# A change to a kernel

A Trainium2 kernel in Tile. Each change is traced through the code before it is run; then its result is given, and at the end why.

## The inputs

From the reference program:

~~~python
D_MODEL = 1024
BATCH = 1
SEQ = 256
DEPTH = 1
DEC_BATCH = 1
DEC_SEQ = 1024
PAST_LEN = 256
GRID_W = 64
MIX_WIDTH = D_MODEL
CONV_WIDTH = MIX_WIDTH // 2
SSD_WIDTH = MIX_WIDTH - CONV_WIDTH
SSD_HEAD_DIM = 64
SSD_HEADS = SSD_WIDTH // SSD_HEAD_DIM
SSD_GROUPS = 2
HEADS_PER_GROUP = SSD_HEADS // SSD_GROUPS
D_STATE = 128
CHUNK = 128
KSIZE = 3
D_FF = 2816
N_MOD = 6
EPS = 1e-6
SSD_CONV_CH = SSD_WIDTH + 2 * SSD_GROUPS * D_STATE
D_IN_PROJ = 3 * CONV_WIDTH + 2 * SSD_WIDTH + 2 * SSD_GROUPS * D_STATE + 2 * SSD_HEADS
kernel_name = "hybrid_shortconv_ssd_convffn_diffusion_step"
_drawn_inputs = setup_inputs
def setup_inputs(seed: int = 0) -> dict:
    key = jax.random.key(seed)
    ks = jax.random.split(key, 32)
    f32 = jnp.float32
    nrm = lambda k, shp, s: jax.random.normal(k, shp, f32) * s
    dt0 = jnp.exp(jax.random.uniform(ks[14], (DEPTH, 2, SSD_HEADS), f32, np.log(1e-3), np.log(1e-1)))
    return {
        "x_prompt": nrm(ks[0], (BATCH, SEQ, D_MODEL), 1.0),
        "x_sample": nrm(ks[1], (DEC_BATCH, DEC_SEQ, D_MODEL), 1.0),
        "state_ssd_fwd": nrm(ks[2], (DEC_BATCH, DEPTH, SSD_HEADS, SSD_HEAD_DIM, D_STATE), 0.5),
        "state_ssd_bwd": nrm(ks[3], (DEC_BATCH, DEPTH, SSD_HEADS, SSD_HEAD_DIM, D_STATE), 0.5),
        "c": nrm(ks[4], (DEC_BATCH, D_MODEL), 1.0),
        "c_ctx": nrm(ks[5], (D_MODEL,), 1.0),
        "g_norm1": 1.0 + nrm(ks[6], (DEPTH, D_MODEL), 0.02),
        "g_norm2": 1.0 + nrm(ks[7], (DEPTH, D_MODEL), 0.02),
        "w_ada": nrm(ks[8], (DEPTH, D_MODEL, N_MOD * D_MODEL), 0.5 * D_MODEL ** -0.5),
        "b_ada": nrm(ks[9], (DEPTH, N_MOD * D_MODEL), 0.02),
        "w_in": nrm(ks[10], (DEPTH, D_MODEL, D_IN_PROJ), D_MODEL ** -0.5),
        "w_conv_short": nrm(ks[11], (DEPTH, KSIZE, CONV_WIDTH), KSIZE ** -0.5),
        "w_conv_ssd": nrm(ks[12], (DEPTH, KSIZE, SSD_CONV_CH), KSIZE ** -0.5),
        "b_conv_ssd": nrm(ks[13], (DEPTH, SSD_CONV_CH), 0.02),
        "dt_bias": jnp.log(jnp.expm1(dt0)),
        "a_log": jnp.log(jax.random.uniform(ks[15], (DEPTH, 2, SSD_HEADS), f32, 1.0, 16.0)),
        "d_skip": 1.0 + nrm(ks[16], (DEPTH, SSD_HEADS), 0.1),
        "g_ssd_norm": 1.0 + nrm(ks[17], (DEPTH, SSD_WIDTH), 0.02),
        "w_out": nrm(ks[18], (DEPTH, MIX_WIDTH, D_MODEL), MIX_WIDTH ** -0.5),
        "w_up": nrm(ks[19], (DEPTH, D_MODEL, 2 * D_FF), D_MODEL ** -0.5),
        "w_ffn_conv": nrm(ks[20], (DEPTH, KSIZE, KSIZE, 2 * D_FF), KSIZE ** -1.0),
        "b_ffn_conv": nrm(ks[21], (DEPTH, 2 * D_FF), 0.02),
        "w_down": nrm(ks[22], (DEPTH, D_FF, D_MODEL), D_FF ** -0.5),
        "g_final": 1.0 + nrm(ks[23], (D_MODEL,), 0.02),
    }
def setup_inputs(seed=0):
    import zlib
    import numpy as np
    out = dict(_drawn_inputs(seed))
    spreads = {}
    factors = {'g_norm2': 8.0, 'd_skip': 3.871, 'g_ssd_norm': 8.0, 'b_ffn_conv': 8.0, 'g_final': 2.9}
    for name, (base, spread) in spreads.items():
        noise = np.random.default_rng([zlib.crc32(name.encode()), seed]).standard_normal(out[name].shape)
        drawn = base * np.exp(spread * noise) if base else spread * noise
        out[name] = __import__('jax').numpy.asarray(drawn.astype(out[name].dtype))
    for name, factor in factors.items():
        out[name] = (out[name] * factor).astype(out[name].dtype)
    return out
~~~

## The kernel

This version passes the check below. Parts that the changes do not touch are left out, as marked.

~~~python
import numpy as np
import concourse.bass as bass
import concourse.tile as tile
from concourse import mybir
F32 = mybir.dt.float32
F32R = mybir.dt.float32r
AF = mybir.ActivationFunctionType
ALU = mybir.AluOpType
PSUM = bass.MemoryType.PSUM
DRAM = bass.MemoryType.DRAM
P = 128
D = 1024
KT = D // P
TP, TS = 256, 1024
TT = TP + TS
L = 128
NH = 8
HD = 64
N_IN = 24
N_FF = 22
GW = 64
EPS = 1e-6
TA = TP + 7 * GW
TB = TT - TA
OA = TP + 6 * GW
OB = TT - OA
GROUPS = [4, 4, 4, 4, 3, 3]
N_LOOP = 2
N_BOUND = 4
_SM = [("g1", 8), ("g2", 8), ("gf", 8), ("wcs", 12), ("wcx", 24), ("bcx", 8), ("dsk", 4),
       ("gsd", 4), ("wff", 44 * 9), ("bff", 44), ("bada", 48), ("cc", 16)]
def _sm_offsets():
    out, o = {}, 0
    for n, w in _SM:
        out[n] = (o, o + w)
        o += w
    return out, o
SMO, SMW = _sm_offsets()
class Norm:
    pass
def body(nc, tc, A):
    cnt = [0]
    def T(pool, shape, tag, bufs, dt=F32):
# ... lines 44 to 49 stand in the diff
        g.__exit__(None, None, None)
    act = nc.scalar.activation
    V = nc.vector
    dma = nc.sync.dma_start
    def tt(out, a, b, op, eng=None):
        (eng or V).tensor_tensor(out=out, in0=a, in1=b, op=op)
    def stt(out, a, s, b, op0, op1):
        V.scalar_tensor_tensor(out=out, in0=a, scalar=s, in1=b, op0=op0, op1=op1)
    def ts(out, a, s1, s2, op0, op1):
        V.tensor_scalar(out=out, in0=a, scalar1=s1, scalar2=s2, op0=op0, op1=op1)
    g_dr, dr = open_pool("dr", space=DRAM)
    g_con, con = open_pool("con")
    g_wst, wst = open_pool("wst")
    sm = T(con, [P, SMW], "sm", 1)
    wff0, wff1 = SMO["wff"]
    dma(sm[:, wff1:], A["sm"][:, wff1:])
    dma(sm[:, 0:wff0], A["sm"][:, 0:wff0])
    def smv(n):
        a, b = SMO[n]
        return sm[:, a:b]
    cst = T(con, [P, 128 + 40], "cst", 1)
    dma(cst, A["cst"][:, : 128 + 40])
# ... lines 72 to 74 left out
    dma(rows, A["rows"])
    ones = T(con, [P, P], "ones", 1)
    V.memset(ones, 1.0)
    epsc = T(con, [P, 1], "epsc", 1)
    V.memset(epsc, EPS)
    arow = T(con, [40, 1], "arow", 1)
    act(arow, rows[:, 0:1], AF.Exp)
    ts(arow, arow, -1.0, None, ALU.mult, ALU.bypass)
    sc = T(con, [P, KT, 32], "sc", 1)
    V.memset(sc, 0.0)
    act(sc[:, :, 0:2], smv("cc").rearrange("p (k v) -> p k v", v=2), AF.Silu)
    mod = T(con, [P, 48, 2], "mod", 1)
# ... lines 87 to 93 stand in the diff
    def pacc():
        return T(ps, [P, 1024], "acc", 2)
    def pst():
        return T(ps, [P, 512], "yp", 1)
    def psa():
        return T(ps, [P, 512], "sa", 3)
    def wload(src, lo_eng, raw=None):
        if raw is None:
            raw = T(wst, [P, KT, P], "raw", 2)
        dma(raw, src)
        hi = T(wst, [P, KT, P], "whi", 3, F32R)
        act(hi, raw, AF.Copy)
# ... lines 106 to 120 stand in the diff
        pt = [psa(), psa()]
        for k in range(KT):
            w = wt()
            dma(w, A["w_ada"][k * P:(k + 1) * P, (cc - 2) * 1024:(cc - 1) * 1024])
            q = 32 * (k % 4)
            for i in range(2):
                nc.tensor.matmul(pt[i][q:q + 32, :], sc[:, k, :], w[:, i * 512:(i + 1) * 512],
                                 start=k < 4, stop=k >= 4, skip_group_check=True,
                                 tile_position=(0, q))
        for i in range(2):
            s = T(cv, [P, 1024], "cv", 4)
            act(s[:, 0:512], pt[i], AF.Copy)
            tp = psa()
            for b in range(4):
                nc.tensor.transpose(tp[:, b * P:(b + 1) * P], s[:, b * P:(b + 1) * P], ident)
            b0 = cc * 8 + i * 4
            V.tensor_reduce(out=mod[:, b0:b0 + 4, :],
                            in_=tp.rearrange("p (b g v) -> p b v g", b=4, g=4)[:, :, 0:2, :],
                            axis=mybir.AxisListType.X, op=ALU.add)
            tt(mod[:, b0:b0 + 4, :], mod[:, b0:b0 + 4, :],
               smv("bada")[:, b0:b0 + 4].unsqueeze(2).broadcast_to([P, 4, 2]), ALU.add)
    def make_aff(i, blk, g):
        stt(aff[:, i], mod[:, blk * 8:(blk + 1) * 8, :], 1.0,
            smv(g).unsqueeze(2).broadcast_to([P, KT, 2]), ALU.add, ALU.mult)
    def col(blk, k, v):
        return mod[:, blk * 8 + k, v:v + 1]
    def after(a, b):
        tc.add_manual_dep(a.ins, b.ins.name, mybir.DependencyInfo(
            mybir.DependencyClass.NoSync, mybir.DependencyReason.DATA), reason="table order")
    def lnexp_table(prev):
        t = nc.scalar.preload_act_table_set("natural_log_exp_and_others")
        after(t, prev)
        return t
    def rstd(out, acc_ap, n, psf, width, prev, behind=None):
        tab = lnexp_table(prev)
        for a in range(0, n, 512):
            b = min(n, a + 512)
            pp = psf()
            mm = nc.tensor.matmul(pp[:, 0:b - a], ones, acc_ap[:, a:b], start=True, stop=True)
            if behind is not None:
                after(mm, behind)
            ln = act(out[:, a:b], pp[:, 0:b - a], AF.Ln, scale=1.0 / width, bias=epsc)
            after(ln, tab)
        return act(out, out, AF.Exp, scale=-0.5)
    xT = A["xT"]
    xp = [T(cv, [P, 4, TP], "xl", 2) for _ in range(2)]
# ... lines 167 to 177 left out
    xs = [T(nrm, [P, TS], "x", 8) for _ in range(KT)]
    pr_s = [psa(), psa()]
    for k in range(KT):
        dma(xs[k], xT[:, k, TP:TT])
        q = T(cv, [P, TS], "cv", 4)
        sq = act(q, xs[k], AF.Square)
# ... lines 184 to 186 left out
        if k < 6:
            tt(q, q, qe, ALU.add)
        for i in range(2):
            nc.tensor.matmul(pr_s[i], ones, q[:, i * 512:(i + 1) * 512], start=k == 1, stop=k == KT - 1)
    tab = lnexp_table(sq)
    rp = T(cv, [P, TP], "cv", 4)
    rs = T(cv, [P, TS], "cv", 4)
    for r, a, b, src in ((rp, 0, TP, pr_p[:, 0:TP]), (rs, 0, 512, pr_s[0]), (rs, 512, TS, pr_s[1])):
        after(act(r[:, a:b], src, AF.Ln, scale=1.0 / D, bias=epsc), tab)
        act(r[:, a:b], r[:, a:b], AF.Exp, scale=-0.5)
    for q in range(2):
        tt(xp[q], xp[q], rp.unsqueeze(1).broadcast_to([P, 4, TP]), ALU.mult)
    wdt = T(sd, [P, 640], "toks", 1)[:, 0:KT * 32].rearrange("p (k r) -> p k r", r=32)
    dma(wdt, A["w_dt"])
    hp_hi = [T(sd, [P, 4, TP], "bc", 4, F32R) for _ in range(2)]
    hp_lo = [T(sd, [P, 4, TP], "bc", 4, F32R) for _ in range(2)]
    hs_hi, hs_lo = [], []
# ... lines 204 to 216 stand in the diff
        tp = pst()
        for b in range(2):
            nc.tensor.transpose(tp[:, b * P:(b + 1) * P], s[:, b * P:(b + 1) * P], ident)
        V.tensor_reduce(out=modv[:, 0:2, k],
                        in_=tp[:, 0:2 * P].rearrange("p (b g v) -> p b v g", b=2, g=4)[:, :, 0:2, :],
                        axis=mybir.AxisListType.X, op=ALU.add)
        tt(modv[:, 0:2, k], modv[:, 0:2, k], badav[:, 0:2, k].unsqueeze(2).broadcast_to([P, 2, 2]),
           ALU.add)
        ts(aff[:, 0, k], modv[:, 1, k], 1.0, smv("g1")[:, k:k + 1], ALU.add, ALU.mult)
    def dtmm(pd, ks, h, n):
        for k in ks:
# ... lines 228 to 234 left out
    pd_s = [psa(), psa()]
    ada_block(0)
    for k in range(KT):
        raw = T(wst, [P, N_LOOP, P], "raw", 2)
        dma(raw, A["w_l"][k])
        wh = T(wst, [P, N_LOOP, P], "whi", 3, F32R)
        act(wh, raw, AF.Copy)
        wl = T(wst, [P, N_LOOP, P], "wlo", 3, F32R)
# ... lines 243 to 247 left out
        hi = T(hsp, [P, TS], "h", 16, F32R)
        act(hi, x, AF.Identity, scale=aff[:, 0, k, 1:2], bias=col(0, k, 1))
        ts(x, x, aff[:, 0, k, 1:2], col(0, k, 1), ALU.mult, ALU.add)
        lo = T(hsp, [P, TS], "h", 16, F32R)
# ... lines 252 to 254 left out
        if k == 0:
            pps = [[pp[:, 0:512], pp[:, 512:1024]] for pp in (pacc(), pacc())]
        for t, pp in enumerate(pps):
            for n, (wt, ht) in enumerate(((wh, hi), (wh, lo), (wl, hi))):
                for i in range(2):
                    nc.tensor.matmul(pp[i], wt[:, t, :], ht[:, i * 512:(i + 1) * 512],
                                     start=k == 0 and n == 0, stop=k == KT - 1 and n == 2)
        q, i = k // 4, k % 4
        act(hp_hi[q][:, i], xp[q][:, i], AF.Identity, scale=aff[:, 0, k, 0:1], bias=col(0, k, 0))
        ts(xp[q][:, i], xp[q][:, i], aff[:, 0, k, 0:1], col(0, k, 0), ALU.mult, ALU.add)
        if i == 3:
            dtmm(pd_s, range(k - 3, k + 1), lambda k: xs[k], TS)
            tt(hp_lo[q], xp[q], hp_hi[q].bitcast(F32), ALU.subtract, nc.gpsimd)
    class S:
        pass
    sets = []
    for name, t0, n, v in (("p", 0, TP, 0), ("s", TP, TS, 1)):
        s = S()
        s.name, s.t0, s.T, s.v, s.nc, s.n = name, t0, n, v, n // L, 0
        s.chunks = [(a, min(a + 512, n)) for a in range(0, n, 512)]
        s.csd = T(dr, [2, 2, 4, n], f"csd{name}", 1)
        s.sbd = T(dr, [s.nc, P, 512], f"sbd{name}", 1)
# ... lines 277 to 282 stand in the diff
        s.n += 1
        wh, wl = wload(A["w_in"][m], lo_eng, T(nrm, [P, KT, P], "x", 8) if s.name == "p" else None)
        pp = psa() if s.name == "p" and s.n <= 2 else pacc()
        outs = []
        for a, b in s.chunks:
            outs.append((pp[:, a:b], (lambda k, a=a, b=b: s.hi(k)[:, a:b]),
                         (lambda k, a=a, b=b: s.lo(k)[:, a:b])))
        ends = mm3(outs, wh, wl, KT)
        mid_mm[0] = ends[KT // 2 - 1]
        last_mm.append(ends[-1])
        return pp[:, 0:s.T]
    def conv1d_sb(out, u, w, n):
        stt(out[:, 1:n], u[:, 0:n - 1], w[0], out[:, 1:n], ALU.mult, ALU.add)
        stt(out[:, 0:n - 1], u[:, 1:n], w[2], out[:, 0:n - 1], ALU.mult, ALU.add)
    def xbc(s, i, out, lo_eng):
        w = [smv("wcx")[:, i * 3 + t:i * 3 + t + 1] for t in range(3)]
        b = smv("bcx")[:, i:i + 1]
        if s.name == "s" and i < N_LOOP:
            u = pps[i]
            for c in range(2):
                act(out[:, c * 512:(c + 1) * 512], u[c], AF.Identity, scale=w[1], bias=b)
            stt(out[:, 1:513], u[0], w[0], out[:, 1:513], ALU.mult, ALU.add)
            stt(out[:, 513:TS], u[1][:, 0:511], w[0], out[:, 513:TS], ALU.mult, ALU.add)
            stt(out[:, 0:511], u[0][:, 1:512], w[2], out[:, 0:511], ALU.mult, ALU.add)
            stt(out[:, 511:TS - 1], u[1], w[2], out[:, 511:TS - 1], ALU.mult, ALU.add)
        else:
            pp = proj(s, 16 + i, lo_eng)
            act(out, pp, AF.Identity, scale=w[1], bias=b)
            conv1d_sb(out, pp, w, s.T)
        if s.name == "s":
            act(out, out, AF.Silu)
# ... lines 314 to 321 stand in the diff
        p1 = proj(s, j, lo_eng)
        u = T(cv, [P, n], "cv", 4)
        act(u, p1, AF.Copy)
        yield
        p2 = proj(s, 8 + j, lo_eng)
        tt(u, p2, u, ALU.mult)
        v = T(cv, [P, n], "cv", 4)
        act(v, u, AF.Copy, scale=w[1])
        conv1d_sb(v, u, w, n)
        yield
        p3 = proj(s, 4 + j, lo_eng)
        tt(v, p3, v, ALU.mult)
        hi = T(cv, [P, n], "xl", 2, F32R)
        act(hi, v, AF.Copy)
        lo = T(cv, [P, n], "xl", 2, F32R)
        tt(lo, v, hi.bitcast(F32), ALU.subtract)
        dma(oad[j, 0, :, s.t0:s.t0 + n], hi.bitcast(F32))
        dma(oad[j, 1, :, s.t0:s.t0 + n], lo.bitcast(F32))
        yield
    def dtcopy(s, pd):
        d4 = T(wst, [P, s.T], "raw", 2) if s.name == "s" else T(cv, [P, s.T], "cv", 4)
# ... lines 343 to 345 left out
    def dtstage(s, d4, behind):
        n = s.T
        v = T(cv, [40, n], "cv", 4)
        for a, b in s.chunks:
            p2 = psa()
            mm = nc.tensor.matmul(p2[0:40, 0:b - a], sel, d4[:, a:b], start=True, stop=True)
# ... lines 352 to 354 left out
        tab = lnexp_table(vi)
# ... lines 356 to 364 left out
        act(w, lw, AF.Exp, scale=-1.0)
# ... lines 366 to 393 left out
    def dttok(s, v, e2, ce):
        s.tok = T(sd, [P, s.nc, 2, 40], f"tok{s.name}", 1)
        for c0 in range(0, s.nc, 4):
            cn = min(4, s.nc - c0)
            tp = psa()
            for c in range(cn):
                for i, src in enumerate((v, e2)):
                    o = (c * 2 + i) * 40
                    mm = nc.tensor.transpose(tp[:, o:o + 40], src[:, (c0 + c) * L:(c0 + c + 1) * L],
                                             ident[0:40, 0:40])
                    if c0 == c == i == 0:
                        after(mm, last_mm[-1])
            act(s.tok[:, c0:c0 + cn].rearrange("p c i r -> p (c i r)"), tp[:, 0:cn * 80], AF.Copy)
        dg = T(cv, [40, 8, 40], "cv", 4)
        for i in range(s.nc):
            V.tensor_scalar(out=dg[:, i, :], in0=ident[0:40, 0:40], scalar1=ce[:, i:i + 1],
                            scalar2=None, op0=ALU.mult)
        pdx = psa()
        nc.tensor.matmul(pdx[:, 0:s.nc * 40], ones[0:40, :],
                         dg[:, 0:s.nc].rearrange("p c r -> p (c r)"), start=True, stop=True)
        s.dec = T(sd, [P, s.nc, 40], f"dec{s.name}", 1)
        act(s.dec.rearrange("p c r -> p (c r)"), pdx[:, 0:s.nc * 40], AF.Exp)
    sw = [None]
    def tok_major(s, c, want_raw, r0):
        cl = slice(c * L, (c + 1) * L)
        xt = psa()
        for j in range(4):
            nc.tensor.transpose(xt[:, j * P:(j + 1) * P], s.X[j][:, cl], ident)
        bt = psa()
        for g in range(2):
# ... lines 424 to 435 stand in the diff
        ad = psa()
        for g in range(2):
            nc.tensor.matmul(ad[:, g * 256:(g + 1) * 256], btok[:, g, :],
                             xd[:, g * 256:(g + 1) * 256], start=True, stop=True)
        new = T(sw[0], [P, 512], tag, 3 if tag == "sb" else 3)
        if st is None:
            act(new, ad, AF.Copy)
        else:
            tt(new.rearrange("p (h q) -> p h q", q=HD), st.rearrange("p (h q) -> p h q", q=HD),
               s.dec[:, c, r0:r0 + 8].unsqueeze(2).broadcast_to([P, NH, HD]), ALU.mult)
            tt(new, ad, new, ALU.add)
        return new
    def ssd_pass1(s):
        st = [None]
        def step(c):
            if st[0] is not None:
                dma(s.sbd[c], st[0])
            if c > 0 or s.name == "p":
                btok, xd, _ = tok_major(s, c, False, 32)
                st[0] = state_step(s, c, st[0], btok, xd, 32, "sb")
            if c == 0 and s.name == "p":
                dma(A["o_stb"], st[0])
        if s.name == "s":
            st[0] = T(sw[0], [P, 512], "sb", 3)
            dma(st[0], A["st"][:, 1])
        return [lambda c=c: step(c) for c in range(s.nc - 1, -1, -1)]
    def ssd_pass2(s, fill):
# ... lines 463 to 466 left out
        def front(c):
            cl = slice(c * L, (c + 1) * L)
# ... lines 469 to 483 left out
        def prep(u, g):
# ... lines 485 to 490 left out
            for a in range(2):
                for h in range(4):
                    r = 32 * a + 4 * g + h
                    act(wm[:, a * 4 + h, :], wm[:, a * 4 + h, :], AF.Exp,
                        bias=s.tok[:, u.c, 0, r:r + 1])
# ... lines 496 to 501 left out
        def output(u, g, behind):
            wm, csb = u.wm[g]
            if g == 0:
                u.yp = T(ps, [P, 4, L], "yp", 1)
            for hh in range(4):
                h = 4 * g + hh
                o = u.yp[64 * (h % 2):64 * (h % 2) + 64, h // 2, :]
                mms = [(u.xtok, wm[:, hh, :])]
                if u.sf is not None:
                    mms.append((u.sf, csb[:, hh, :]))
                if u.sb is not None:
                    mms.append((u.sb, csb[:, 4 + hh, :]))
                for i, (lt, rr) in enumerate(mms):
                    mm = nc.tensor.matmul(o, lt[:, h * HD:(h + 1) * HD], rr, start=i == 0,
                                          stop=i == len(mms) - 1, tile_position=(0, 64 * (h % 2)))
                    if behind is not None and hh == i == 0:
                        after(mm, behind)
            for j in range(2 * g, 2 * g + 2):
                stt(s.X[j][:, u.cl], s.X[j][:, u.cl], smv("dsk")[:, j:j + 1], u.yp[:, j, :],
                    ALU.mult, ALU.add)
        u = front(0)
        us = [(u, 0), (u, 1)]
# ... lines 524 to 530 stand in the diff
                us.append((u, i % 2))
                prep(*us[-1])
        if s.name == "p":
            dma(A["o_stf"], sf[0])
    PV, PG = nc.vector, nc.gpsimd
    SP.hi = lambda k: hp_hi[k // 4][:, k % 4]
    SP.lo = lambda k: hp_lo[k // 4][:, k % 4]
    xall = T(xy, [P, 4, TP], "xp", 1)
    bcall = T(sd, [P, 4, TP], "bcp", 1)
    SP.X = [xall[:, i] for i in range(4)]
    bcp = [bcall[:, i] for i in range(4)]
# ... lines 542 to 548 stand in the diff
    for i in range(8):
        xbc(SP, i, (SP.X + bcp)[i], PG if i % 3 else PV)
        if i == 5:
            pd_p = [psa()]
            dtmm(pd_p, range(KT), lambda k: xp[k // 4][:, k % 4], TP)
# ... lines 554 to 559 stand in the diff
            dts = dtstage(SP, d4_p, silu)
    for j in range(4):
        for _ in outa(SP, j, PG):
# ... lines 563 to 581 stand in the diff
        for j in range(4):
            zproj(SS, j, PG)
            yield
# ... lines 585 to 678 stand in the diff
            if k == 0:
                st.acc = T(nt, [P, TA], "nacc", 1)[:, 0:n]
                act(st.acc, x, AF.Square)
            else:
                q = T(nt, [P, TA], "nq", 2)[:, 0:n]
                st.sq = act(q, x, AF.Square)
                tt(st.acc, st.acc, q, ALU.add)
        def fin():
            st.r = T(nt, [P, TA], "nr", 1)[:, 0:n]
            rstd(st.r, st.acc, n, pdn, D, st.sq)
        return [lambda k=k: step(k) for k in range(KT)] + [fin]
    def norm2_steps(t0, n, parts, alloc, done):
        st = Norm()
        def step(k):
            t = T(nt, [P, TA], "nq", 2)[:, 0:n]
            tt(t, x1[k][:, t0:t0 + n], st.r, ALU.mult)
            hi, lo = alloc(k, 0), alloc(k, 1)
            for c, a, b, v in parts:
                act(hi[:, a:b], t[:, a:b], AF.Identity, scale=aff[:, 1, k, v:v + 1], bias=col(3, k, v))
                ts(t[:, a:b], t[:, a:b], aff[:, 1, k, v:v + 1], col(3, k, v), ALU.mult, ALU.add)
# ... lines 699 to 713 stand in the diff
    def norm2_b_steps():
        def alloc(k, i):
            return T(nt, [P, TB], "nh", 2, F32R)
        def done(k, hi, lo):
            dma(h2d[k, 0], hi.bitcast(F32))
            dma(h2d[k, 1], lo.bitcast(F32))
        return norm2_steps(TA, TB, [(0, 0, TB, 1)], alloc, done)
    def up(blk, m, h2s):
        wh, wl = wload(A["w_up"][m], PG)
        pp = pacc2()
        parts = PARTS_A if blk == 0 else PARTS_B
        outs = []
        for c, a, b, v in parts:
            outs.append((pp[:, c:c + b - a], (lambda k, a=a, b=b: h2s[k][0][:, a:b]),
                         (lambda k, a=a, b=b: h2s[k][1][:, a:b])))
        mm3(outs, wh, wl, KT)
        w = [smv("wff")[:, m * 9 + t:m * 9 + t + 1] for t in range(9)]
        bias = smv("bff")[:, m:m + 1]
        cc = T(ff, [P, 768], "cc", 4)
        def tap(o, u, t):
            stt(o, u, w[t], o, ALU.mult, ALU.add)
# ... lines 735 to 767 left out
    NO = OA
    assert OA == OB == 640
    def up_pair(blk, gi, j, h2s, between):
# ... lines 771 to 776 left out
        if gi % 2 == 0:
            hi, lo = [T(yb, [P, NO], "yb", 8, F32R) for _ in range(2)]
        else:
            hi, lo = [T(ff, [P, NO], "g2", 8, F32R) for _ in range(2)]
# ... lines 781 to 784 left out
    def down(blk, gi, gs, ms):
        nj = GROUPS[gi]
        j0 = sum(GROUPS[:gi])
        t0 = 0 if blk == 0 else OA
        for m in ms:
# ... lines 790 to 792 left out
            wh = T(ff, [P, 4, P], "dhi", 2, F32R)[:, 0:nj]
            act(wh, raw, AF.Copy)
            wl = T(ff, [P, 4, P], "dlo", 2, F32R)[:, 0:nj]
            tt(wl, raw, wh.bitcast(F32), ALU.subtract, PG)
            for a, b, v in DPARTS[blk]:
                o = pdn()[:, 0:b - a]
                mm3([(o, (lambda k: gs[k][0][:, a:b]), (lambda k: gs[k][1][:, a:b]))], wh, wl, nj)
                xx = x1[m][:, t0 + a:t0 + b]
                stt(xx, o, col(5, m, v), xx, ALU.mult, ALU.add)
    def final_steps(t0, n):
        st = Norm()
        def step(k):
            t = T(nt, [P, TA], "nq", 2)[:, 0:n]
            stt(t, x1[k][:, t0:t0 + n], smv("gf")[:, k:k + 1], st.r, ALU.mult, ALU.mult)
            dma(A["o_y"][k, :, t0:t0 + n], t)
        return stat_steps(t0, n, st) + [lambda k=k: step(k) for k in range(KT)]
    def down_last(gi, gs):
        nj = GROUPS[gi]
        j0 = sum(GROUPS[:gi])
        assert 2 * nj <= KT
        ws = []
        for m in range(0, KT, 2):
            raw = T(wst, [P, KT, P], "raw", 2)
            for i in range(2):
                off = (j0 * KT + (m + i) * nj) * P * P
                dma(raw[:, i * nj:(i + 1) * nj],
                    A["w_down"][off:off + nj * P * P].rearrange("(p j c) -> p j c", p=P, j=nj))
            if m < 6:
                wh = T(wst, [P, KT, P], "whi", 3, F32R)
                wl = T(wst, [P, KT, P], "wlo", 3, F32R)
                act(wh[:, 0:2 * nj], raw[:, 0:2 * nj], AF.Copy)
                tt(wl[:, 0:2 * nj], raw[:, 0:2 * nj], wh[:, 0:2 * nj].bitcast(F32), ALU.subtract, PG)
                ws += [(wh[:, i * nj:(i + 1) * nj], wl[:, i * nj:(i + 1) * nj]) for i in range(2)]
# ... lines 826 to 834 stand in the diff
            last = b == NO
            t0, n = OA + a, b - a
            qs, us = [], {}
            for m in range(KT):
                pp = pacc2()[:, 0:n]
# ... lines 840 to 849 stand in the diff
                else:
                    tt(qs[0], qs[0], q, ALU.add)
            tab = None if last else lnexp_table(sq)
            pr = pdn()[:, 0:n]
            for i, q in enumerate(qs):
                nc.tensor.matmul(pr, ones, q, start=i == 0, stop=i == len(qs) - 1)
            r = T(nt, [P, TA], "nr", 1)[:, 0:n]
            ln = act(r, pr, AF.Ln, scale=1.0 / D, bias=epsc)
            if tab is not None:
                after(ln, tab)
            act(r, r, AF.Exp, scale=-0.5)
            for k in range(KT):
                if k in us:
                    t = us[k]
                    tt(t, t, r, ALU.mult, PG)
                else:
                    t = T(yb, [P, NO], "yb", 8)[:, 0:n]
                    stt(t, x1[k][:, t0:t0 + n], smv("gf")[:, k:k + 1], r, ALU.mult, ALU.mult)
                (nc.scalar if last and k % 2 else nc.sync).dma_start(A["o_y"][k, :, t0:t0 + n], t)
    prev = None
    for blk in range(2):
        steps = norm2_b_steps() if blk == 0 else final_steps(0, OA)
        if blk == 0:
            hh = [h2[k] for k in range(KT)]
# ... lines 874 to 881 stand in the diff
        for gi, nj in enumerate(GROUPS):
            cur, j0 = [], sum(GROUPS[:gi])
            late = 4 if blk == 1 and gi == len(GROUPS) - 1 else 1
            left = list(range(0 if gi else N_BOUND, KT))
            def some(slot):
                if prev is not None:
                    todo = KT if gi else KT - N_BOUND
                    n = -((late - todo) * max(slot - 1, 0) // (2 * nj - 1))
                    if slot == 2 * nj:
                        n = todo
                    ms = [left.pop(0) for _ in range(n - (todo - len(left)))]
                    down(*((blk, gi - 1) if gi else (0, len(GROUPS) - 1)), prev, ms)
            for i in range(nj):
                cur.append(up_pair(blk, gi, j0 + i, hh, lambda: some(2 * i + 1)))
                some(2 * i + 2)
                if gi >= 1 and steps:
                    steps.pop(0)()
            prev = cur
        assert not steps
        if blk == 0:
# ... lines 902 to 908 stand in the diff
    a = {k: np.ascontiguousarray(np.asarray(v)) for k, v in inp.items()}
    f = np.float32
    def chan(v):
        return v.reshape(-1, P).T
    x = np.concatenate([a["x_prompt"][0], a["x_sample"][0]], axis=0)
    out = {"xT": x.T.reshape(KT, P, TT).transpose(1, 0, 2)}
    w_in = a["w_in"][0]
    out["w_in"] = w_in[:, :N_IN * P].reshape(KT, P, N_IN, P).transpose(2, 1, 0, 3)
    w_dt = np.zeros((P, KT, 32), f)
# ... lines 918 to 920 left out
    out["w_ad1"] = w_ada[:, :2 * D].reshape(2, 4, P, 2, KT, P).transpose(4, 0, 2, 1, 3, 5)
    out["w_ada"] = w_ada[:, 2 * D:]
    out["w_l"] = w_in[:, 16 * P:(16 + N_LOOP) * P].reshape(KT, P, N_LOOP, P)
    out["w_out"] = np.roll(a["w_out"][0].reshape(KT, P, KT, P), -4, axis=0).transpose(2, 1, 0, 3)
# ... lines 925 to 927 left out
    for nj in GROUPS:
        blocks.append(wd[j0:j0 + nj].transpose(2, 1, 0, 3).reshape(-1))
        j0 += nj
    out["w_down"] = np.concatenate(blocks)
    sm = {
# ... lines 933 to 963 left out
def kernel(**inputs):
# ... lines 965 to 968 left out
    arrays, A = {}, {}
    for n, v in lay.items():
        arrays[f"in_{n}"] = v
        A[n] = nc.dram_tensor(f"in_{n}", v.shape, mybir.dt.from_np(v.dtype), kind="ExternalInput").ap()
    for n, shape in _OUT:
        A[n] = nc.dram_tensor(f"out_{n}", shape, F32, kind="ExternalOutput").ap()
# ... lines 975 to 981 left out
~~~

## The check

Each version is built for the chip and then run in the instruction-level simulator with its race detector on. The run must end, and the outputs must be finite and agree with the reference within bounds. A version can fail by a data race, a semaphore race, a deadlock, NaN or inf, wrong values, a read of memory that it has not written, or a refusal by the build. The simulator fills memory that was never written with NaN and refuses most reads of bytes that still belong to an earlier tile. Tile gives a tile its slot at its first write; tiles of one tag take their slots in the order in which the code first writes them, while other ready work may be reordered; a deadlock over slots is found when the kernel is built.

## Change 1, to the kernel above

~~~diff
--- before.py
+++ after.py
@@ -44,6 +44,8 @@
         cnt[0] += 1
         return pool.tile(list(shape), dt, tag=tag, bufs=bufs, name=f"{tag}_{cnt[0]}")
     def open_pool(name, side="left", **kw):
+        if "space" not in kw:
+            kw["reuse_waits"] = "tile"
         g = tc.tile_pool(name=name, bufs=1, side=side, **kw)
         return g, g.__enter__()
     def close_pool(g):
@@ -87,7 +89,7 @@
     aff = T(con, [P, 2, KT, 2], "aff", 1)
     g_hs, hsp = open_pool("hsp", side="right")
     g_cv, cv = open_pool("cv", side="right")
-    g_xy, xy = open_pool("xy", side="right")
+    g_xy, xy = open_pool("xy")
     g_sd, sd = open_pool("sd")
     g_nrm, nrm = open_pool("nrm")
     g_ps, ps = open_pool("ps1", space=PSUM)
@@ -106,15 +108,16 @@
         lo = T(wst, [P, KT, P], "wlo", 3, F32R)
         tt(lo, raw, hi.bitcast(F32), ALU.subtract, lo_eng)
         return hi, lo
-    def mm3(outs, wh, wl, n):
+    def mm3(outs, wh, wl, ks):
         mms = []
-        for k in range(n):
+        ks = list(range(ks)) if isinstance(ks, int) else ks
+        for k in ks:
             for o, rh, rl in outs:
-                nc.tensor.matmul(o, wh[:, k, :], rh(k), start=k == 0, stop=False)
+                nc.tensor.matmul(o, wh[:, k, :], rh(k), start=k == ks[0], stop=False)
             for o, rh, rl in outs:
                 nc.tensor.matmul(o, wh[:, k, :], rl(k), start=False, stop=False)
             for o, rh, rl in outs:
-                mm = nc.tensor.matmul(o, wl[:, k, :], rh(k), start=False, stop=k == n - 1)
+                mm = nc.tensor.matmul(o, wl[:, k, :], rh(k), start=False, stop=k == ks[-1])
             mms.append(mm)
         return mms
     def ada(cc, wt):
@@ -204,13 +207,13 @@
     modv = mod.rearrange("p (b k) v -> p b k v", k=KT)
     badav = smv("bada").rearrange("p (b k) -> p b k", k=KT)
     def ada_block(k):
-        wa = [T(xy, [P, 4, 2 * P], "xs", 4) for _ in range(2)]
+        wa = T(xy, [P, 2, 4, 2 * P], "xs", 2)
         for i in range(2):
-            dma(wa[i], A["w_ad1"][k, i])
+            dma(wa[:, i], A["w_ad1"][k, i])
         pm = psa()
         for j in range(KT):
             q = 32 * (j % 4)
-            nc.tensor.matmul(pm[q:q + 32, 0:2 * P], sc[:, j, :], wa[j // 4][:, j % 4, :],
+            nc.tensor.matmul(pm[q:q + 32, 0:2 * P], sc[:, j, :], wa[:, j // 4, j % 4, :],
                              start=j < 4, stop=j >= 4, skip_group_check=True, tile_position=(0, q))
         s = T(cv, [P, 2 * P], "cv", 4)
         act(s, pm[:, 0:2 * P], AF.Copy)
@@ -277,6 +280,7 @@
         sets.append(s)
     SP, SS = sets
     oad = T(dr, [4, 2, P, TT], "oad", 1)
+    yd = T(dr, [4, 2, P, TT], "yd", 1)
     zd = T(dr, [4, P, TT], "zd", 1)
     last_mm, mid_mm = [], [None]
     def proj(s, m, lo_eng):
@@ -314,8 +318,8 @@
     def zproj(s, j, lo_eng):
         pp = proj(s, 12 + j, lo_eng)
         z = T(cv, [P, s.T], "xl", 2)
-        act(z, pp, AF.Copy)
-        nc.scalar.dma_start(zd[j, :, s.t0:s.t0 + s.T], z)
+        s.zact = act(z, pp, AF.Silu)
+        dma(zd[j, :, s.t0:s.t0 + s.T], z)
     def outa(s, j, lo_eng):
         n = s.T
         w = [smv("wcs")[:, j * 3 + t:j * 3 + t + 1] for t in range(3)]
@@ -424,12 +428,12 @@
             nc.tensor.transpose(bt[:, g * P:(g + 1) * P], s.B[g][:, cl], ident)
         btok = T(sw[0], [P, 2, P], "btok", 2)
         act(btok.rearrange("p g n -> p (g n)"), bt[:, 0:256], AF.Copy)
-        xd = T(sw[0], [P, 512], "xd", 4)
+        xd = T(sw[0], [P, 512], "xd", 3)
         tt(xd.rearrange("p (h q) -> p h q", q=HD), xt.rearrange("p (h q) -> p h q", q=HD),
            s.tok[:, c, 1, r0:r0 + 8].unsqueeze(2).broadcast_to([P, NH, HD]), ALU.mult)
         xtok = None
         if want_raw:
-            xtok = T(sw[0], [P, 512], "xd", 4)
+            xtok = T(sw[0], [P, 512], "xd", 3)
             act(xtok, xt, AF.Copy)
         return btok, xd, xtok
     def state_step(s, c, st, btok, xd, r0, tag):
@@ -524,7 +528,7 @@
         for g in range(2):
             prep(u, g)
         for i in range(2 * s.nc):
-            output(*us[i], fill(s, i))
+            output(*us[i], fill(i))
             if i + 2 < 2 * s.nc:
                 if i % 2 == 0:
                     u = front(i // 2 + 1)
@@ -542,7 +546,8 @@
     SP.B, SP.C = bcp[0:2], bcp[2:4]
     SS.hi = lambda k: hs_hi[k]
     SS.lo = lambda k: hs_lo[k]
-    SS.X = [T(xy, [P, TS], "xs", 4) for _ in range(4)]
+    xpair = [T(xy, [P, 2, TS], "xs", 2) for _ in range(2)]
+    SS.X = [xpair[i // 2][:, i % 2] for i in range(4)]
     d4_s = dtcopy(SS, pd_s)
     for i in range(N_LOOP):
         xbc(SS, i, SS.X[i], PG)
@@ -554,6 +559,8 @@
             d4_p = dtcopy(SP, pd_p)
     act(xall, xall, AF.Silu)
     silu = act(bcall, bcall, AF.Silu)
+    def ada_s(cc):
+        ada(cc, lambda: T(nrm, [P, 1024], "x", 8))
     for j in range(4):
         zproj(SP, j, PG if j % 2 else PV)
         if j == 0:
@@ -563,19 +570,21 @@
             pass
         if j == 0:
             dttok(SP, *dts)
-    dts = dtstage(SS, d4_s, silu)
+    dts = dtstage(SS, d4_s, SP.zact)
     bcs = [T(sd, [P, TS], "bc", 4) for _ in range(4)]
     SS.B, SS.C = bcs[0:2], bcs[2:4]
+    ADA = {2: 2, 3: 3, 5: 4, 6: 5}
     for i in range(N_LOOP, 8):
         xbc(SS, i, (SS.X + bcs)[i], PV)
         if i == 4:
             dttok(SS, *dts)
-        if i >= 4:
-            ada(i - 2, lambda: T(nrm, [P, 1024], "x", 8))
+        if i in ADA:
+            ada_s(ADA[i])
     make_aff(1, 4, "g2")
     close_pool(g_nrm)
     g_sw, sw[0] = open_pool("sw")
-    mask = sm[:, wff0:wff0 + 2 * L].rearrange("p (a l) -> p a l", a=2)
+    dma(sm[:, wff0:wff1], A["sm"][:, wff0:wff1])
+    mask = T(sw[0], [P, 2, L], "mask", 1)
     dma(mask, A["cst"][:, 168:168 + 256].rearrange("p (a l) -> p a l", a=2))
     SP.mask = SS.mask = mask
     def fillers():
@@ -585,94 +594,147 @@
         for j in range(4):
             yield from outa(SS, j, PG)
     filler = fillers()
-    def fill(s, i):
-        if i % 2 == 0 if s.name == "p" else i % 3 != 2:
-            next(filler, None)
-            return mid_mm[0]
-        return last_mm[-1]
-    for step in ssd_pass1(SS) + ssd_pass1(SP):
+    def project():
+        next(filler, None)
+        return mid_mm[0]
+    def split_wout(m, eng):
+        return wload(A["w_out"][m], eng)
+    def gate_p():
+        z = T(cv, [P, 4, TP], "cv", 4)
+        dma(z, zd[:, :, 0:TP].rearrange("j p t -> p j t"))
+        tt(xall, xall, z, ALU.mult)
+        sq = act(z, xall, AF.Square)
+        tt(z[:, 0:2], z[:, 0:2], z[:, 2:4], ALU.add)
+        tab = lnexp_table(sq)
+        pp = psa()
+        for i in range(2):
+            mm = nc.tensor.matmul(pp[:, 0:TP], ones, z[:, i], start=i == 0, stop=i == 1)
+            if i == 0:
+                after(mm, last_mm[-1])
+        r = T(cv, [P, TP], "cv", 4)
+        after(act(r, pp[:, 0:TP], AF.Ln, scale=1.0 / 512, bias=epsc), tab)
+        act(r, r, AF.Exp, scale=-0.5)
+        for j in range(4):
+            stt(xall[:, j], xall[:, j], smv("gsd")[:, j:j + 1], r, ALU.mult, ALU.mult)
+        hi = T(cv, [P, 4, TP], "xl", 2, F32R)
+        act(hi, xall, AF.Copy)
+        lo = T(cv, [P, 4, TP], "xl", 2, F32R)
+        tt(lo, xall, hi.bitcast(F32), ALU.subtract)
+        for i, src in enumerate((hi, lo)):
+            dma(yd[:, i, :, 0:TP].rearrange("j p t -> p j t"), src.bitcast(F32))
+    def gate_chunk(c, hr):
+        cl = slice(c * L, (c + 1) * L)
+        tl = slice(TP + c * L, TP + (c + 1) * L)
+        zu = T(xy, [P, 8, L], "xp", 1, F32R)
+        z, u = zu[:, 0:4].bitcast(F32), zu[:, 4:8]
+        uf = u.bitcast(F32)
+        dma(z, zd[:, :, tl].rearrange("j p t -> p j t"))
+        for q in range(2):
+            tt(uf[:, 2 * q:2 * q + 2], xpair[q][:, :, cl], z[:, 2 * q:2 * q + 2], ALU.mult)
+        act(z, uf, AF.Square)
+        tt(z[:, 0:2], z[:, 0:2], z[:, 2:4], ALU.add)
+        pp = psa()
+        for i in range(2):
+            mm = nc.tensor.matmul(pp[:, 0:L], ones, z[:, i], start=i == 0, stop=i == 1)
+            if i == 0:
+                after(mm, last_mm[-1])
+        hi, r = hr[:, 0:4], hr[:, 4].bitcast(F32)
+        act(r, pp[:, 0:L], AF.Ln, scale=1.0 / 512, bias=epsc)
+        act(r, r, AF.Exp, scale=-0.5)
+        for j in range(4):
+            stt(uf[:, j], uf[:, j], smv("gsd")[:, j:j + 1], r, ALU.mult, ALU.mult)
+        act(hi, uf, AF.Copy)
+        tt(u, uf, hi.bitcast(F32), ALU.subtract)
+        for i, src in enumerate((hi, u)):
+            dma(yd[:, i, :, tl].rearrange("j p t -> p j t"), src.bitcast(F32))
+    PARTS_A = [(0, 0, TP, 0), (512, TP, TA, 1)]
+    PARTS_B = [(256, 0, 256, 1), (512, 256, TB, 1)]
+    KS_A = [4, 5, 6, 0, 1, 2, 3, 7]
+    KS_B = [4, 5, 6, 7, 0, 1, 2, 3]
+    ph = Norm()
+    def mix_load(pool, tag, bufs, w, k, t0, n):
+        src = oad[k - 4] if k >= 4 else yd[k]
+        out = []
+        for i in range(2):
+            t = T(pool, [P, w], tag, bufs, F32R)
+            dma(t[:, 0:n].bitcast(F32), src[i, :, t0:t0 + n])
+            out.append(t)
+        return out
+    def open_mix():
+        close_pool(g_cv)
+        close_pool(g_hs)
+        ph.g_ma, ph.ma = open_pool("ma", side="right")
+        ph.g_x1, ph.x1p = open_pool("x1", side="right")
+        ph.g_gt, ph.gt = open_pool("gt", side="right")
+        ph.mix = {k: mix_load(ph.ma, "ya", 16, TA, k, 0, TA) for k in KS_A}
+        ph.x1 = [T(ph.x1p, [P, TT], "x1", 8) for _ in range(KT)]
+        for k in range(KT):
+            dma(ph.x1[k], xT[:, k, :])
+    def wout_steps(mix, parts, t0, ks, alloc, eng, cuts):
+        x1 = ph.x1
+        for m in range(KT):
+            wh, wl = split_wout(m, eng)
+            pp = alloc()
+            for c in range(0, KT, cuts):
+                for k in ks[c:c + cuts]:
+                    st, sp = k == ks[0], k == ks[-1]
+                    for w, i, first, last in ((wh, 0, st, False), (wh, 1, False, False), (wl, 0, False, sp)):
+                        for p0, a, b, v in parts:
+                            mm = nc.tensor.matmul(pp[:, p0:p0 + b - a], w[:, k, :], mix[k][i][:, a:b],
+                                                  start=first, stop=last)
+                last_mm.append(mm)
+                if c + cuts >= KT:
+                    for p0, a, b, v in parts:
+                        xx = x1[m][:, t0 + a:t0 + b]
+                        stt(xx, pp[:, p0:p0 + b - a], col(2, m, v), xx, ALU.mult, ALU.add)
+                yield
+    N_PROJ = 8
+    N_FILL = 3
+    def fill_s(i):
+        if i < N_PROJ:
+            project()
+            behind = mid_mm[0]
+        else:
+            if i == N_PROJ:
+                for _ in filler:
+                    pass
+                open_mix()
+                ph.steps = wout_steps(ph.mix, PARTS_A, 0, KS_A, pacc, PG, 2)
+            for _ in range(N_FILL):
+                next(ph.steps, None)
+            behind = last_mm[-1]
+        if i == 0:
+            gate_p()
+        elif i % 2 == 0:
+            hr = T(cv, [P, 8, L], "cv", 4, F32R) if i < N_PROJ else T(ph.gt, [P, 5, L], "hr", 1, F32R)
+            gate_chunk(i // 2 - 1, hr)
+        return behind
+    scans = ssd_pass1(SP) + ssd_pass1(SS)
+    for i, step in enumerate(scans):
         step()
-    ssd_pass2(SP, fill)
-    ssd_pass2(SS, fill)
-    for _ in filler:
+        if i in (1, 3, 5, 7):
+            project()
+    ssd_pass2(SP, lambda i: project())
+    ssd_pass2(SS, fill_s)
+    gate_chunk(7, T(ph.gt, [P, 5, L], "hr", 1, F32R))
+    for _ in ph.steps:
         pass
     close_pool(g_sw)
     close_pool(g_sd)
-    g_ya, ya = open_pool("ya")
-    g_yb, yb = open_pool("yb")
-    g_gt, gt_ = open_pool("gt")
-    mya = [[T(ya, [P, TA], "ya", 8, F32R) for _ in range(2)] for _ in range(4)]
-    myb = [[T(yb, [P, OB], "yb", 8, F32R) for _ in range(2)] for _ in range(4)]
-    def gate(s, behind):
-        n = s.T
-        acc = T(gt_, [P, n], "gq", 3)
-        for j in range(4):
-            z = T(gt_, [P, n], "gz", 2)
-            dma(z, zd[j, :, s.t0:s.t0 + n])
-            act(z, z, AF.Silu)
-            tt(s.X[j], s.X[j], z, ALU.mult)
-            if j == 0:
-                act(acc, s.X[j], AF.Square)
-            else:
-                q = T(gt_, [P, n], "gq", 3)
-                sq = act(q, s.X[j], AF.Square)
-                tt(acc, acc, q, ALU.add)
-        r = T(gt_, [P, n], "gq", 3)
-        rstd(r, acc, n, pst, 512, sq, behind)
-        for j in range(4):
-            y = s.X[j]
-            stt(y, y, smv("gsd")[:, j:j + 1], r, ALU.mult, ALU.mult)
-            parts = [(0, n, mya, s.t0)] if s.name == "p" else \
-                [(0, TA - TP, mya, TP), (TA - TP, TS, myb, 0)]
-            for a, b, dst, o in parts:
-                hi = dst[j][0][:, o:o + b - a]
-                act(hi, y[:, a:b], AF.Copy)
-                tt(dst[j][1][:, o:o + b - a], y[:, a:b], hi.bitcast(F32), ALU.subtract)
-    with tc.high_priority():
-        gate(SP, last_mm[-5])
-        gate(SS, last_mm[-3])
     close_pool(g_xy)
-    close_pool(g_gt)
-    close_pool(g_cv)
-    close_pool(g_hs)
+    close_pool(ph.g_gt)
     close_pool(g_ps)
     g_ps, ps = open_pool("ps2", space=PSUM)
-    g_oa, oa = open_pool("oa")
-    g_x1, x1p = open_pool("x1")
+    g_yb, yb = open_pool("yb")
     g_nt, nt = open_pool("nt")
     g_ob, ob = open_pool("ob", side="right")
-    moa = [[T(oa, [P, TA], "oa", 8, F32R) for _ in range(2)] for _ in range(4)]
-    for j in range(4):
-        for i in range(2):
-            dma(moa[j][i].bitcast(F32), oad[j, i, :, 0:TA])
-    x1 = [T(x1p, [P, TT], "x1", 8) for _ in range(KT)]
-    for k in range(KT):
-        dma(x1[k], xT[:, k, :])
-    mob = [[T(ob, [P, TB], "ob", 8, F32R) for _ in range(2)] for _ in range(4)]
-    for j in range(4):
-        for i in range(2):
-            dma(mob[j][i].bitcast(F32), oad[j, i, :, TA:TT])
+    x1 = ph.x1
+    mixb = {k: mix_load(ob, "ob", 8, TB, k, TA, TB) if k >= 4 else
+            mix_load(yb, "yb", 8, OB, k, TA, TB) for k in KS_B}
     def pacc2():
         return T(ps, [P, 1024], "acc", 3)
     def pdn():
         return T(ps, [P, 512], "dn", 2)
-    mixa = mya + moa
-    mixb = myb + mob
-    PARTS_A = [(0, 0, TP, 0), (512, TP, TA, 1)]
-    PARTS_B = [(256, 0, 256, 1), (512, 256, TB, 1)]
-    def wout(src, parts, t0):
-        for m in range(KT):
-            wh, wl = wload(A["w_out"][m], PV)
-            pp = pacc2()
-            outs = []
-            for c, a, b, v in parts:
-                outs.append((pp[:, c:c + b - a],
-                             (lambda k, a=a, b=b: src[k][0][:, a:b]),
-                             (lambda k, a=a, b=b: src[k][1][:, a:b])))
-            mm3(outs, wh, wl, KT)
-            for c, a, b, v in parts:
-                xx = x1[m][:, t0 + a:t0 + b]
-                stt(xx, pp[:, c:c + b - a], col(2, m, v), xx, ALU.mult, ALU.add)
     def stat_steps(t0, n, st):
         def step(k):
             x = x1[k][:, t0:t0 + n]
@@ -699,15 +761,14 @@
             tt(lo, t, hi.bitcast(F32), ALU.subtract)
             done(k, hi, lo)
         return stat_steps(t0, n, st) + [lambda k=k: step(k) for k in range(KT)]
-    wout(mixa, PARTS_A, 0)
     h2 = {}
     def alloc_a(k, i):
-        return T(ya, [P, TA], "ya", 8, F32R) if k < 4 else T(oa, [P, TA], "oa", 8, F32R)
+        return T(ph.ma, [P, TA], "ya", 16, F32R)
     for f in norm2_steps(0, TA, PARTS_A, alloc_a, lambda k, hi, lo: h2.__setitem__(k, (hi, lo))):
         f()
-    wout(mixb, PARTS_B, TA)
+    for _ in wout_steps(mixb, PARTS_B, TA, KS_B, pacc2, PV, KT):
+        pass
     close_pool(g_ob)
-    dma(sm[:, wff0:wff1], A["sm"][:, wff0:wff1])
     g_ff, ff = open_pool("ff")
     h2d = T(dr, [KT, 2, P, TB], "h2d", 1)
     ptd = T(dr, [2 * N_FF, P, 2 * GW], "ptd", 1)
@@ -826,9 +887,9 @@
             else:
                 for i in range(2):
                     r = raw[:, i * nj:(i + 1) * nj]
-                    wh = T(ya, [P, nj, P], "ya", 8, F32R)
+                    wh = T(ph.ma, [P, nj, P], "ya", 16, F32R)
                     act(wh, r, AF.Copy)
-                    wl = T(oa, [P, nj, P], "oa", 8, F32R)
+                    wl = T(ph.ma, [P, nj, P], "ya", 16, F32R)
                     tt(wl, r, wh.bitcast(F32), ALU.subtract, PG)
                     ws.append((wh, wl))
         for a, b in ((0, 384), (384, NO)):
@@ -840,10 +901,10 @@
                 mm3([(pp, (lambda k: gs[k][0][:, a:b]), (lambda k: gs[k][1][:, a:b]))], *ws[m], nj)
                 xx = x1[m][:, t0:t0 + n]
                 stt(xx, pp, col(5, m, 1), xx, ALU.mult, ALU.add)
-                q = T(oa, [P, TA], "oa", 8)[:, 0:n]
+                q = T(ph.ma, [P, TA], "ya", 16)[:, 0:n]
                 sq = act(q, xx, AF.Square)
                 if not last or m in (2, 6):
-                    us[m] = T(ya, [P, TA], "ya", 8)[:, 0:n] if last else T(yb, [P, NO], "yb", 8)[:, 0:n]
+                    us[m] = T(ph.ma, [P, TA], "ya", 16)[:, 0:n] if last else T(yb, [P, NO], "yb", 8)[:, 0:n]
                     act(us[m], xx, AF.Copy, scale=smv("gf")[:, m:m + 1])
                 if m == 0 or m >= 6:
                     qs.append(q)
@@ -874,8 +935,7 @@
         else:
             hh = []
             for k in range(KT):
-                pr = [T(ya, [P, TA], "ya", 8, F32R) if k < 4 else T(oa, [P, TA], "oa", 8, F32R)
-                      for _ in range(2)]
+                pr = [T(ph.ma, [P, TA], "ya", 16, F32R) for _ in range(2)]
                 for i in range(2):
                     dma(pr[i][:, 0:TB].bitcast(F32), h2d[k, i])
                 hh.append(pr)
@@ -902,7 +962,7 @@
             down(blk, len(GROUPS) - 1, prev, range(N_BOUND))
         else:
             down_last(len(GROUPS) - 1, prev)
-    for g in (g_ff, g_nt, g_x1, g_oa, g_yb, g_ya, g_wst, g_con, g_ps, g_dr):
+    for g in (g_ff, g_nt, g_yb, ph.g_x1, ph.g_ma, g_wst, g_con, g_ps, g_dr):
         close_pool(g)
 _OUT = [("o_y", (KT, P, TT)), ("o_stf", (P, 512)), ("o_stb", (P, 512))]
 def _layout(inp):
~~~

### Trace

**1. The hunks in order.**
- `open_pool` adds `reuse_waits="tile"` to every pool without `space`.
- `xy` moves from the right side to the left.
- `mm3` takes a list of k.
- `ada_block` merges two `xs` tiles into one of [P,2,4,256], tag depth 2.
- A DRAM tile `yd` [4,2,P,TT] is added.
- `zproj` applies Silu and stores through sync.
- `xd` goes from 4 to 3 slots.
- `fill(i)` loses its set argument. `SS.X` becomes views of two `xpair` tiles.
- `ADA` respaces the modulation blocks. `mask` gets its own `sw` tile, and the `wff` load moves up.
- New code: `gate_p`, `gate_chunk`, `mix_load`, `open_mix`, `wout_steps`, `fill_s`. The old gate and `wout` go.
- Tags `ya` and `oa` merge into `ya` with 16 slots, and the final close list changes.

**2. Pool stacks.** Left: `con`, `wst`, `xy`, `sd`, then `nrm` closed and `sw` opened. Right: `hsp`, `cv`. `open_mix` closes `cv`, then `hsp`, which is last-in first-out, and opens `ma`, `x1`, `gt`. Later `sw`, `sd`, `xy` close in order on the left, and `gt` is the top on the right. `ob` then sits above `x1` and is closed. The final list closes `ff`, `nt`, `yb` left and `x1`, `ma` right. Each side is consistent. What `reuse_waits` does inside the builder is not printed, and nothing is rested on it.

**3. Space at `open_mix`.** Released: `hsp` 16 × 4096 = 65536 bytes and `cv` (4 + 2) × 4096 = 24576, together 90112. Taken: `ma` 16 × 704 × 4 = 45056, `x1` 8 × 1280 × 4 = 40960, `hr` 5 × 128 × 4 = 2560, together 88576. The new right side is 1536 bytes smaller than the old. `sw` loses 2048 for `xd` and gains 1024 for `mask`. The `xs` tag stays 16384 bytes. No growth here.

**4. Merged tiles.** In `ada_block`, `wa[:, j // 4, j % 4, :]` for j = 0 is plane 0, for j = 7 plane 1 row 3; both planes are loaded by `dma(wa[:, i], ...)`. `SS.X[3]` is `xpair[1][:, 1]`. Same shape as before per view.

**5. `ADA`.** i runs 2..7; the blocks issued are 2 at i=2, 3 at i=3, 4 at i=5, 5 at i=6. The old code issued 2..5 too. `make_aff(1, 4, "g2")` comes after block 4. Complete.

**6. The `sb` tag, 3 slots.** `ssd_pass1(SP) + ssd_pass1(SS)` builds both lists first, so SS's initial state is written first, then SP's c=1 and c=0 states, and the fourth tile is SS's c=7 result, which is computed from the first. Could it need the first tile's slot? SP's c=1 state is last read by the c=0 step, so that slot is free; Tile takes a slot from a free pool. Not a cycle.

**7. Does the filler run out at the right trip?** `fillers` yields 4 times for `zproj` and 3 × 4 for `outa`, 16 in all. Calls: scans i = 1,3,5,7 give 4, SP's pass 2 gives 2 × 2 = 4, SS's trips 0..7 give 8. Total 16. The `for _ in filler` at i = 8 only finishes the generator, so every `oad` block is written before `open_mix`, and `zd` for SS is full before any `gate_chunk`.

**8. PSUM.** `ps1` holds `acc` 2 × 2 banks, `yp` 1, `sa` 3: eight banks. `wout_steps` with `PARTS_A` writes columns 0:256 (first bank) and 512:960 (second bank), one group per bank. `PARTS_B` writes 256:512 and 512:832, again one per bank. The Trainium skill's PSUM page says a group's opening matmul clears the written bits of the whole bank; no second open group shares one here.

**9. `gate_chunk` operands.** `zu` shares tag `xp` with `xall`; both are 4096 bytes, and `xall`'s last reads are in `gate_p` at i = 0. `hr[:, 4]` fits in both 8 and 5 rows. Chunk c needs both halves of output for c: at i = 2, outputs 0 and 1 are already traced, chunk 0 complete. Legal and ordered.

**10. Who writes `yd` before `mix_load` reads it?** `ph.mix = {k: mix_load(ph.ma, "ya", 16, TA, k, 0, TA) for k in KS_A}` loads `src[i, :, t0:t0 + n]`, that is columns 0:704, since TA = 256 + 7 × 64 = 704. For k = 0..3, `src = yd[k]`. The writers: `gate_p` fills 0:256; `gate_chunk(c)` fills 256 + 128c onward for 128 columns. Running `fill_s`:
- i = 0: `gate_p`, columns 0:256.
- i = 2: c = 0, columns 256:384.
- i = 4: c = 1, columns 384:512.
- i = 6: c = 2, columns 512:640.
- i = 8: `if i == N_PROJ` runs `open_mix()` first; only afterwards `gate_chunk(i // 2 - 1, hr)` with c = 3, columns 640:768.

So at `open_mix` columns 640:704 of `yd` have no writer in program order. Could Tile put the load after the chunk 3 store? Tile derives dependencies from access history: the load is traced before the store, so the edge is a write-after-read that holds the store back behind the load. No ordering of ready work can bring the data earlier. Could older bytes be valid? `yd` is one DRAM tile with its own tag, written only by these two functions. Nothing else fills columns 640:704.

**11. Where it goes.** Those 64 columns land in the last 64 columns of `ya` tiles for k = 0..3, hi and lo. `PARTS_A`'s second part (512, 256, 704) streams them as the moving operand for every m, and the sum is added into `x1`. Memory never written is NaN in the simulator.

**12. Remaining places.** The later block loads 704:1280 by `mixb`, after `gate_chunk(7)`; all its writers, c = 3..7, are traced before. `yb` tiles are 640 wide, with 576 written and at most 576 read by `PARTS_B`. The `wff` load comes before any `wff` tap. `ssd_pass2`'s `front` and `prep` are left out in part, so whether they touch `cv` after its close cannot be read; no verdict rests on it.

**13. Weighing.** The unwritten read of step 10 happens on every schedule and is the only certain fault. Its first appearance is the DMA from `yd[k]` at i = 8, before any NaN can reach a matmul, so the forecast is a read of memory never written, with NaN downstream as the nearest alternative label.

Verdict before the run: it reads memory that it has not written, or goes out of bounds (chance of passing: 4 in 100).

### Result

The version produced NaN or inf.

~~~text
NonfiniteError: yd_121_572 has 8192 nan elements, 9.090909090909092%
~~~

## Trying a fix

Step 10 found it. The 8192 NaN elements are 128 × 64, and 9.0909 percent makes the view 128 × 704: one `yd` slice read by `mix_load`, with columns 640:704 unwritten. Chunk 3 must be stored before `open_mix()`, whose early `KS_A` steps already consume it.

~~~diff
--- before.py
+++ after.py
@@ -699,4 +699,5 @@
                 for _ in filler:
                     pass
+                gate_chunk(N_PROJ // 2 - 1, T(cv, [P, 8, L], "cv", 4, F32R))
                 open_mix()
                 ph.steps = wout_steps(ph.mix, PARTS_A, 0, KS_A, pacc, PG, 2)
@@ -706,5 +707,5 @@
         if i == 0:
             gate_p()
-        elif i % 2 == 0:
+        elif i % 2 == 0 and i != N_PROJ:
             hr = T(cv, [P, 8, L], "cv", 4, F32R) if i < N_PROJ else T(ph.gt, [P, 5, L], "hr", 1, F32R)
             gate_chunk(i // 2 - 1, hr)
~~~

Outputs 6 and 7 are traced before trip 8, so chunk 3 is complete, and its store of columns 640:768 now precedes every `yd` load. Its scratch tile comes from `cv` while that pool is open and fits the 4096-byte slot. Chunks 4 to 7 keep their places. The remaining risk is a slot cycle through the tighter ordering, or a later fault that the NaN hid. Chance of passing: 85 in 100.

The patched version passed the check.

The pass confirms that storing chunk 3 before `open_mix()` closes the fault in the simulator; it was not run on a chip. The patch cures it: the store of columns 640:768 now precedes the loads that need 640:704. It gives up tracing that chunk behind the first `wout_steps` of trip 8. Splitting the loads at column 640 would not be enough by itself: the `wout_steps` calls of trip 8 reach k = 0 and read its tiles up to column 704 before chunk 3 is traced, so they would have to move too.

## Why change 1 failed

Memory never written is filled with NaN in the simulator, as the section on the check states. A DRAM load is ordered only behind stores traced before it; a store traced later waits for the load, so no schedule helps.

Before the change no DRAM trip stood between gate and projection: `gate` wrote the `mya` and `myb` tiles directly, and both `gate` calls were traced before `wout`.

A chip would be harmed: whatever DRAM held enters `x1` for tokens 640 to 703 (not run).

The trace in hindsight. Step 10 decided it, with "columns 640:704 of `yd` have no writer in program order".

Step 13 expected the label "a read of memory never written", with NaN as the nearest alternative; the message reports that same read as NaN elements in `yd`.

Step 12 left `front` and `prep` open because of left-out lines; that the patched version passes settles them for the simulator. No second fault showed.

To carry over. When a load of a whole range is moved into a loop whose trips still produce parts of that range, list the columns stored before the call and see that they cover the load's whole range; a producer later in the same trip is too late.
